# A change to a kernel

A Trainium2 kernel in Tile. Each change is traced through the code before it is run; then its result is given, and at the end why.

## The inputs

From the reference program:

~~~python
D_MODEL = 1024
BATCH = 1
SEQ = 512
DEPTH = 2
M_HEADS = 4
M_HEAD_DIM = 128
M_WIDTH = M_HEADS * M_HEAD_DIM
M_CONV = 4
M_CHUNK = 128
M_INIT = -1e30
ROPE_DIM = 64
ROPE_THETA = 10000.0
S_HEADS = 8
S_HEAD_DIM = ROPE_DIM
S_WIDTH = S_HEADS * S_HEAD_DIM
S_KV_RANK = 256
IDX_HEADS = 4
IDX_DIM = ROPE_DIM
IDX_TOPK_MAX = 256
S_QBLOCK = 64
DA_HEADS = 4
DA_HEAD_DIM = ROPE_DIM
DA_V_DIM = 2 * DA_HEAD_DIM
DA_WIDTH = DA_HEADS * DA_V_DIM
DA_QBLOCK = 128
N_BRANCH = 3
BRANCH_WIDTH = 512
FF_DIM = ((8 * D_MODEL + 3 * 256 - 1) // (3 * 256)) * 256
EPS = 1e-6
_SEG_SIZES = (
    2 * M_WIDTH,
    M_WIDTH,
    M_WIDTH,
    2 * M_HEADS,
    S_WIDTH,
    S_KV_RANK,
    IDX_HEADS * IDX_DIM,
    IDX_DIM,
    IDX_HEADS,
    2 * DA_HEADS * DA_HEAD_DIM,
    2 * DA_HEADS * DA_HEAD_DIM,
    DA_WIDTH,
    N_BRANCH * D_MODEL,
)
IN_COLS = sum(_SEG_SIZES)
EXPAND = 2
D_INNER = EXPAND * D_MODEL
NEG = -1e30
A_WIDTH = D_INNER // 2
POOL_SIZES = (2, 4, 8, 16)
B_GROUPS = 4
def setup_inputs(seed=0):
    out = dict(first_inputs(seed))
    for name, value in second_inputs(seed + 1).items():
        if name != "x":
            out[name + "_2"] = value
    return out
def setup_inputs(seed=0):
    import zlib
    import numpy as np
    out = dict(_drawn_inputs(seed))
    spreads = {}
    factors = {'b_gate': 6.873,
     'mlstm_conv_b': 3.14,
     'mlstm_norm_g': 5.177,
     'dsa_kv_norm_g': 8.0,
     'dsa_q_norm_g': 8.0,
     'dsa_k_norm_g': 8.0,
     'diff_q_norm_g': 4.37,
     'diff_k_norm_g': 4.245,
     'diff_lambda': 4.205,
     'diff_out_norm_g': 3.55,
     'even_norm_2': 7.877,
     'even_pool_scale_2': 8.0,
     'even_bs_2': 8.0,
     'odd_norm_2': 8.0}
    for name, (base, spread) in spreads.items():
        noise = np.random.default_rng([zlib.crc32(name.encode()), seed]).standard_normal(out[name].shape)
        drawn = base * np.exp(spread * noise) if base else spread * noise
        out[name] = __import__('jax').numpy.asarray(drawn.astype(out[name].dtype))
    for name, factor in factors.items():
        out[name] = (out[name] * factor).astype(out[name].dtype)
    return out
~~~

## The kernel

This version passes the check below. Parts that the changes do not touch are left out, as marked.

~~~python
import math
from contextlib import ExitStack
import concourse.bass as bass
import concourse.tile as tile
from concourse import mybir
from concourse._compat import with_exitstack
from concourse.masks import make_identity
FT = mybir.dt.float32
FR = mybir.dt.float32r
AF = mybir.ActivationFunctionType
OP = mybir.AluOpType
AX = mybir.AxisListType
P = 128
D = 1024
T = 512
NT = T // P
KD = D // P
# ... lines 18 to 22 left out
C_MQK, C_MV, C_MO, C_IF, C_SQ, C_CKV, C_IK, C_DQ, C_DK, C_DV, C_G = (
    0, 1024, 1536, 2048, 2056, 2568, 3080, 3148, 3660, 4172, 4684)
SLOTS = 8
NDIL = 3
DILS = (1, 4, 16)
POOLS = (2, 4, 8, 16)
MIXING = ("dq", "dv", "dk", "mo", "mq", "mv", ("gate", 2, 0), "mk", ("gate", 2, 1), "sv", "sk", "sq",
          ("gate", 0, 0), ("gate", 0, 1), ("br", 2), ("gate", 1, 0), ("br", 0), ("gate", 1, 1), ("br", 1))
BRANCHES = [item[1] for item in MIXING if item[0] == "br"]
FREE = "free"
# ... lines 33 to 39 stand in the diff
class Engine:
    def __init__(self, net, eng, name):
        self.net, self.eng, self.name = net, eng, name
    def __getattr__(self, op):
        f = getattr(self.eng, op)
        if not callable(f):
            return f
        def call(*a, **kw):
            self.net.count(self.name, op, a + tuple(kw.values()))
# ... lines 49 to 57 left out
class Stream:
    def __init__(self, net, gen, limit=LIMIT):
        self.net, self.gen, self.limit = net, gen, limit
        self.ready = net.now
        self.done = self.free = False
        self.free_at = self.stored = 0.0
    def advance(self):
        net = self.net
        if self.done or net.now < self.ready or net.behind(self.limit):
            return
        prev, net.cur = net.cur, self
        self.last = (None, 0.0)
        v = next(self.gen, self)
        net.cur = prev
        self.done = v is self
        if (self.done or v == FREE) and not self.free:
            self.free, self.free_at = True, self.ready
# ... lines 75 to 81 left out
        self.at = self.net.now
# ... lines 83 to 88 left out
class Net:
# ... lines 90 to 95 left out
        self.wp = pool("wp")
        self.tp = pool("tp")
        self.pp = pool("pp", space=bass.MemoryType.PSUM)
        self.dp = pool("dp", space=bass.MemoryType.DRAM)
        self.evacs, self.streams, self.outs = [], [], []
        self.segs, self.units = [], []
        self.seg_at = 0
        self.loaded = self.split_upto = self.used = 0
        self.now = 0.0
        self.t = dict.fromkeys(("tensor", "vector", "scalar", "gpsimd", "sync"), 0.0)
        self.cur = self.split_after = self.after_squares = None
        self.slots = {tag: [0.0] * n for tag, n in {**BUFS, **CAPS}.items()}
    def tile(self, pool, shape, tag, bufs, dt=FT):
        self.n += 1
        return pool.tile(list(shape), dt, name=f"{tag}_{self.n}", tag=tag, bufs=bufs)
    def buf(self, tag, shape=(P, T), dt=FT):
        return self.tile(self.tp, shape, tag, BUFS[tag], dt)
    def s4(self, shape=(P, 2, T), dt=FT):
        return self.buf("s4", shape, dt)
    def tmp(self, shape=(P, T)):
        return self.buf("tmp", shape)
# ... lines 117 to 122 left out
    def ps(self, tag, shape=(P, T)):
        return self.tile(self.pp, shape, tag, {"g": 4, "s": 2, "t": 2}[tag])
    def scratch(self):
        return self.tile(self.dp, (NT, P, T), "scr", 48)
    def chunks(self, n):
        out = Chunks()
        for a in range(0, n, 2):
            w = min(2, n - a)
            hi, lo = self.s4((P, w, T), FR), self.s4((P, w, T), FR)
# ... lines 132 to 155 left out
        if s and s.last[0] not in (None, name) and op != "memset":
# ... lines 157 to 165 left out
    def spawn(self, gen, rank=0, limit=LIMIT):
        s = Stream(self, gen, limit)
        s.rank = rank
        self.streams.append(s)
        self.streams.sort(key=lambda s: s.rank)
        return s
    def evac(self, gen):
        s = Stream(self, gen, 1e9)
        s.ready += LAG
        self.evacs.append(s)
        return s
    def run(self, gens, width):
        gens, live = list(gens), []
        while gens or live:
            live = [s for s in live if not s.done]
            if gens and len(live) < width:
                live.append(Stream(self, gens.pop(0)))
            for s in live:
                s.advance()
            yield
    def advance(self):
        for s in list(self.evacs):
            s.advance()
        self.evacs = [s for s in self.evacs if not s.done]
        self.feed()
        for s in list(self.streams):
            s.advance()
        self.streams = [s for s in self.streams if not s.done]
    def idle(self):
        assert self.now < 1e7, "stuck"
        self.now += 60.0
        self.t["tensor"] = max(self.t["tensor"], self.now)
        self.advance()
    def wait(self, *handles):
# ... lines 200 to 203 left out
    def until(*handles):
        while not all(h.over() for h in handles):
            yield
    def can(self, tag, n=1):
        return sum(t <= self.now for t in self.slots[tag]) >= n
    def grab(self, tag, n=1):
        for _ in range(n):
            self.slots[tag].remove(min(self.slots[tag]))
    def take(self, **need):
        while not all(self.can(tag, n) for tag, n in need.items()):
            yield
        for tag, n in need.items():
            self.grab(tag, n)
# ... lines 217 to 219 left out
    def give(self, tag, n=1, store=False):
        at = (self.cur.ready if self.cur else self.now) + (LOAD if store else 0.0)
        self.slots[tag] += [at] * n
    def hold(self, tag, n=1):
        while not self.can(tag, n):
            self.idle()
        self.grab(tag, n)
    def store(self, dst, src):
        s = self.cur
        ready = s.ready
        self.nc.sync.dma_start(dst, src)
        s.stored = s.ready
        s.ready = ready
    def want(self, key, w, r0, nk, c0, n, parts=None):
        step = max(1, 1024 // n)
        first = len(self.units)
        for k in range(0, nk, step):
            kn = min(step, nk - k)
            rows = w[r0 + k * P:r0 + (k + kn) * P, :]
            at, srcs = 0, []
# ... lines 240 to 249 stand in the diff
            self.nc.sync.dma_start(raw[:, :, at:at + width], src)
        u[3] = (raw, self.arrive)
        self.loaded += 1
    def split_unit(self):
        nc = self.nc
        u = self.units[self.split_upto]
        self.grab("w")
# ... lines 257 to 277 stand in the diff
        name, u0, u1 = self.segs[self.seg_at]
        assert name == key, (name, key)
        self.seg_at += 1
        n = self.units[u0][2]
        no = NT if side == "A" else -(-n // P)
        at = [(u, j) for u in range(u0, u1) for j in range(self.units[u][1])]
        nk = len(at)
        assert nk == len(x), (key, nk, len(x))
        ks, os, full = range(nk), range(no), slice(0, T)
        if order == "halves":
            a, b = slice(0, T // 2), slice(T // 2, T)
            steps = [(o, k, a) for k in ks for o in os] + [(o, k, b) for o in os for k in ks]
        elif order == "pair":
# ... lines 291 to 293 left out
        else:
            cut = next((k for k in ks if at[k][0] >= u0 + 2), nk)
# ... lines 296 to 298 left out
        ps, handles, begun = {}, {}, set()
        for q, (o, k, t) in enumerate(steps):
            u, j = at[k]
            if before:
                self.wait(*(before[o:o + 1] if side == "A" else before[t.start // P:t.stop // P]))
# ... lines 304 to 309 left out
            while self.split_upto <= u or self.now < self.units[u][4]:
                self.idle()
            if ready:
                self.wait(ready[k])
            wh, wl = self.units[u][3][j]
            xh, xl = x[k]
            s = slice(o * P, min((o + 1) * P, n) if side == "B" else (o + 1) * P)
            if side == "A":
                out, ops = ps[o][:, :n], ((xh[:, s], wh), (xh[:, s], wl), (xl[:, s], wh))
            else:
                out = ps[o][:s.stop - s.start, t]
                ops = ((wh[:, s], xh[:, t]), (wh[:, s], xl[:, t]), (wl[:, s], xh[:, t]))
            for p, (a, b) in enumerate(ops):
                nc.tensor.matmul(out, a, b, start=(k == 0 and p == 0), stop=(k == nk - 1 and p == 2))
            if last_of_unit[u] == q:
                self.used = u + 1
                self.slots["w"].append(self.now + LAG)
            if last_of_out[o] == q:
                handles[o] = self.evac(evac(o, ps[o]))
# ... lines 329 to 334 stand in the diff
    def rstd(self, ss, n, count):
        nc = self.nc
        ms = self.small(n)
        nc.vector.tensor_scalar(ms, ss, 1.0 / count, EPS, op0=OP.mult, op1=OP.add)
        r = self.small(n)
        nc.gpsimd.tensor_tensor(r, ms, self.nhalf[:, :n], op=OP.pow)
        return r
    def gains(self, src1d):
        self.hold("pt", 2)
        gb = [self.buf("pt") for _ in range(2)]
# ... lines 345 to 350 left out
    def columns(self, src2d, rows, dst):
        nc = self.nc
        yield from self.take(tmp=1)
        t = self.tmp((P, P))
        nc.sync.dma_start(t[:rows, :], src2d)
        yield from self.step(t=1)
# ... lines 357 to 367 left out
    def ld(self, src, shape=(P, NT, P)):
# ... lines 369 to 372 left out
        self.nc.scalar.activation(dst, ps, AF.Tanh, scale=0.5)
        yield
        self.nc.vector.scalar_tensor_tensor(dst, dst, 1.0, ps, op0=OP.add, op1=OP.mult)
        yield FREE
    def setup(self):
# ... lines 378 to 381 left out
        self.x, arrive = [], []
# ... lines 383 to 405 left out
        self.xh = cp.tile([P, KD, T], FR, name="xh")
        self.xl = cp.tile([P, KD, T], FR, name="xl")
        self.xT = [(self.xh[:, k, :], self.xl[:, k, :]) for k in range(KD)]
# ... lines 409 to 412 left out
        self.normed = [self.evac(self.norm_tile(i, gb)) for i in range(NT)]
# ... lines 414 to 425 left out
        self.last = cp.tile([P, P], FT, name="last")
        nc.gpsimd.memset(self.last, 0.0)
        nc.gpsimd.affine_select(self.last, self.last, pattern=[[0, P]], compare_op=OP.not_equal, fill=1.0,
                                base=-(P - 1), channel_multiplier=1)
# ... lines 430 to 432 left out
        yield from self.take(tmp=2)
# ... lines 434 to 465 left out
    def out_tile(self, i, gb, ss):
        nc = self.nc
        x = self.x[i]
        yield from self.take(tmp=2)
        xn = [self.tmp(), self.tmp()]
        cols = [slice(hf * T, (hf + 1) * T) for hf in range(2)]
# ... lines 472 to 489 left out
    def rope(self, out3, z3, c2, s2, h, t2):
        nc = self.nc
        s4 = s2.rearrange("p (o t d) -> p o t d", o=1, t=2).to_broadcast([P, h, 2, 32])
# ... lines 493 to 498 left out
        yield from self.take(tmp=2)
# ... lines 500 to 513 left out
    def pair_load(self, scr, pair, tag="ld"):
# ... lines 515 to 518 left out
        yield from self.take(t=1)
# ... lines 520 to 525 left out
    def pair_setup(self, heads, pair, q, k, v):
        yield from self.take(ld=3, y=1, qk=2)
        nq, nk = self.pair_load(q, pair), self.pair_load(k, pair)
        vn = self.pair_load(v, pair)
# ... lines 530 to 536 left out
    def pair_over(self, y, scr, pair):
        self.give("ld")
        self.give("qk", 2)
        yield
        self.store(scr[:, :, pair * P:(pair + 1) * P].rearrange("i p c -> p i c"), y)
        self.give("y", store=True)
# ... lines 543 to 547 left out
    def two_scores(self, w, qs, ks, i):
        ps = self.ps("s"), self.ps("s")
        ts = slice(i * P, (i + 1) * P)
        for n, (a, b) in enumerate(((0, 0), (0, 1), (1, 0))):
            for c in range(2):
                hp = slice(c * 64, c * 64 + 64)
                eng = self.nc.tensor if c == 0 else self.nc.tensor.eng
                eng.matmul(ps[c][:, :w], qs[hp, a, ts], ks[hp, b, :w], start=(n == 0), stop=(n == 2))
        return ps
    def softmax(self, ps, w, bias, scale, total):
        nc = self.nc
        s = self.buf("s")
        m = self.small(1)
        nc.vector.tensor_tensor_reduce(s[:, :w], ps[:, :w], bias, -scale, BIG, op0=OP.add, op1=OP.min, accum_out=m)
        nc.scalar.activation(s[:, :w], s[:, :w], AF.Exp, bias=m, scale=-1.0, accum_out=total)
        return s
    def transpose_probs(self, p, w):
        yield from self.take(t=1)
        tr = self.transposed([p[:, j * P:(j + 1) * P] for j in range(w // P)])
        self.give("s")
        pt = self.buf("pt")
# ... lines 569 to 576 stand in the diff
        self.give("t")
        self.give("tmp")
    def indexer(self, iq, ik, iw, out):
        nc = self.nc
        def part(i, pair):
            w = (i + 1) * P
            yield from self.take(s=2, S=2)
            rs = []
            for ps in self.two_scores(w, iq[pair], ik, i):
                rs.append(self.buf("s"))
                nc.scalar.activation(rs[-1][:, :w], ps[:, :w], AF.Relu)
                self.give("S")
            yield
            if pair == 0:
                out.append(self.tile(self.tp, (P, w), f"tk{i}", 1))
            while len(out) < i:
# ... lines 593 to 605 left out
        yield from self.run([part(i, pair) for i in range(1, NT) for pair in range(2)], 2)
    def topk(self, score, out):
        nc = self.nc
        for wk in score:
# ... lines 610 to 614 left out
            nc.vector.tensor_scalar(wk, wk, -3.35e38, NEG, op0=OP.is_gt, op1=OP.mult)
            yield
        out += [self.tri] + score
    def dsa(self, q, k, v, bias, out):
        nc = self.nc
        heads = {}
        def part(pair, i):
            while pair not in heads:
                yield
            qs, ks, vn, y = heads[pair]
            w = (i + 1) * P
            yield from self.take(s=2, S=2)
            tot = self.small(2)
            pr = []
            for c, ps in enumerate(self.two_scores(w, qs, ks, i)):
                pr.append(self.softmax(ps, w, bias[i], 0.125, tot[:, c:c + 1]))
                self.give("S")
# ... lines 632 to 655 stand in the diff
        items = [setup(0)]
        for pair in range(4):
            ps = parts(pair)
            if pair < 3:
                ps.insert(len(ps) // 2, setup(pair + 1))
            items += ps
        yield from self.run(items, width)
    def diff(self, q, k, v, lamn, gout, out):
        nc = self.nc
        heads = {}
        def part(h, i):
            while h not in heads:
                yield
            qs, ks, vn, y = heads[h]
            w = (i + 1) * P
            yield from self.take(s=2, S=2)
            tot = self.small(2)
            pr = []
# ... lines 674 to 685 left out
            pt = yield from self.transpose_probs(pr[0], w)
            yield
            yield from self.take(t=1)
            yp = self.ps("t")
# ... lines 690 to 707 left out
        yield from self.take(tmp=2, pad=1)
# ... lines 709 to 712 left out
        nc.scalar.activation(y, ps, AF.Identity, bias=cb[:, j:j + 1], scale=cw[:, 3, j:j + 1])
# ... lines 714 to 719 left out
        nc.scalar.activation(th, y, AF.Tanh, scale=0.5)
# ... lines 721 to 726 left out
    def gates_if(self, gt, c, b, ct):
        nc = self.nc
        f = gt[:, :, 4:8]
        S = (P, NT, 4)
# ... lines 731 to 733 left out
        nc.scalar.activation(e, a, AF.Exp, scale=-1.0)
# ... lines 735 to 747 left out
        yield from self.step(t=1)
        ps = self.ps("t")
# ... lines 750 to 753 left out
        yield from self.step(t=1, tmp=1)
# ... lines 755 to 917 left out
    def project(self, key, src, scale, after=None, ready=None):
# ... lines 919 to 925 left out
        handles, sums = None, [None] * NT
        for half in range(2):
            c = slice(half * T, (half + 1) * T)
            xo = [None] * NT
            def load(i, half=half, c=c, xo=xo):
                yield from self.until(*old_h[half][i:i + 1])
                if after:
                    yield from self.until(*(ready or []))
                    xo[i] = x[i][:, c]
                else:
                    yield from self.take(tmp=1)
                    xo[i] = self.tmp()
                nc.sync.dma_start(xo[i], old[i][:, c])
                yield
            loads = [self.evac(load(i)) for i in range(NT)]
            def evac(i, ps, half=half, c=c, xo=xo, loads=loads):
                yield from self.until(loads[i])
                t = xo[i]
                nc.vector.scalar_tensor_tensor(t, ps, scale, t, op0=OP.mult, op1=OP.add)
                yield FREE
                self.store(new[i][:, c], t)
                if not after:
                    self.give("tmp", store=True)
                elif half == 0:
                    sums[i] = self.tile(self.tp, (P, 2), "sums", 5)
                    yield from self.take(tmp=1)
                    nc.scalar.activation(self.tmp(), t, AF.Square, accum_out=sums[i][:, 0:1])
                    self.give("tmp")
                else:
                    yield from after(i, sums[i])
            handles = new_h[half] = self.gemm((key, half), src, evac, "A", "whole" if half else "split", ready=ready)
        return handles
    def plan(self):
        ins, want = self.ins, self.want
        for li in range(2):
# ... lines 961 to 964 left out
            cols = {"dq": C_DQ, "dk": C_DK, "dv": C_DV, "mq": C_MQK, "mk": C_MQK + T, "mv": C_MV, "mo": C_MO, "sq": C_SQ}
# ... lines 966 to 978 left out
            for f0, fn in FF_PARTS:
# ... lines 980 to 983 left out
                for half in range(2):
                    want((("down", f0), half), ins["w_down"][li], f0 * P, fn, half * T, T)
        w, wo = ins["even_w_in_2"][0], ins["even_w_out_2"][0]
        for half in range(2):
            want(("v", half), w, 0, KD, 3 * D + half * T, T)
        for g in range(2):
            want(("u", g), w, 0, KD, 2 * D + g * T, T)
            want(("gb", g), w, 0, KD, 4 * D + g * T, T)
        for half in range(2):
            want(("oe0", half), wo, D, KD, half * T, T)
        for g in range(2):
            want(("a", g), w, 0, KD, g * T, T)
            want(("ga", g), w, 0, KD, D + g * T, T)
            for gg in range(2):
                want(("pool", g, gg), ins["even_pool_w_2"][0, g * 2 + gg], 0, 2, 0, 256)
        for half in range(2):
            want(("oe1", half), wo, 0, KD, half * T, T)
# ... lines 1001 to 1011 stand in the diff
                     parts=[((part * NDIL + g) * D + sl * P, P) for g in range(NDIL)])
        for g in range(2):
            for seg in (1, 2, 0, 3):
                want(("d", seg, g), w, 0, KD, o2 + seg * D + g * T, T)
            for half in range(2):
                want(("oo1" if g == 0 else "oo0", half), wo, g * D, KD, half * T, T)
    def layer_consts(self, li):
        nc, ins = self.nc, self.ins
# ... lines 1020 to 1054 left out
        yield from self.take(tmp=2)
# ... lines 1056 to 1059 left out
        pr = self.tmp((P, 2, 64))
        nc.vector.tensor_mul(pr, l4[:, :, 0, :], l4[:, :, 1, :])
        s = self.small(2)
        nc.vector.reduce_sum(s, pr, axis=AX.X)
# ... lines 1064 to 1070 left out
    def layer(self, li):
# ... lines 1072 to 1078 left out
        def evac(i, ps):
            ts = slice(i * P, (i + 1) * P)
            yield from self.take(tmp=2)
            sq = self.tmp()
            ss = self.small(1)
            nat = self.tmp((P, 4, P))
            nc.scalar.activation(sq[:, :256], ps[:, :256], AF.Square, accum_out=ss)
            self.rope(nat[:, 2:4, :].rearrange("p a (b d) -> p (a b) d", d=64),
                      ps[:, 256:].rearrange("p (h d) -> p h d", d=64), self.rc[:, i, :], self.rs[:, i, :], 4,
                      sq[:, 256:].rearrange("p (h d) -> p h d", d=64))
            self.give("tmp")
            r = self.rstd(ss, 1, 256)
            yield
            nc.vector.scalar_tensor_tensor(nat[:, 0:2, :].rearrange("p a b -> p (a b)"), ps[:, :256], r, self.k["gkv"],
                                           op0=OP.mult, op1=OP.mult)
            yield FREE
            yield from self.take(t=1)
            tr = self.transposed([nat[:, j, :] for j in range(4)]).rearrange("p (a t) -> p a t", t=P)
            self.give("tmp")
            self.split(ck_hi[:, :, ts], ck_lo[:, :, ts], tr[:, 0:2, :])
            for pr in range(2):
                self.split(iqs[pr][:, 0, ts], iqs[pr][:, 1, ts], tr[:, 2 + pr, :])
            self.give("t")
# ... lines 1102 to 1105 left out
        def evac(o, ps):
            yield from self.take(tmp=2)
            raw, nat = self.tmp(), self.tmp((P, NT, 2, 64))
            nc.scalar.copy(raw[:76, :], ps[:76, :])
            yield FREE
            yield from self.take(t=1)
            tr = self.ps("t")
            for i in range(NT):
                nc.tensor.transpose(tr[:, i * 76:(i + 1) * 76], raw[:76, i * P:(i + 1) * P], self.ident[:76, :76])
            self.give("tmp")
            yield
            z = tr[:, :NT * 76].rearrange("p (i d) -> p i d", d=76)
            k2 = nat[:, :, 0, :]
            t2 = nat[:, :, 1, :]
            nc.vector.tensor_mul(k2, z[:, :, 0:64], self.rc)
            for a, b in ((0, 32), (32, 0)):
                nc.vector.tensor_mul(t2[:, :, a:a + 32], z[:, :, b:b + 32], self.rs[:, :, a:a + 32])
            nc.vector.tensor_add(k2, k2, t2)
            nc.vector.tensor_copy(t2, k2)
            nc.vector.tensor_scalar(iw, z[:, :, 64:68], 0.0625, None, op0=OP.mult)
            nc.vector.tensor_add(gt, z[:, :, 68:76], self.k["ifb"][:, None, :].to_broadcast([P, NT, 8]))
            self.give("t")
            yield from self.step(t=1)
            tr = self.transposed([nat[:, i].rearrange("p a b -> p (a b)") for i in range(NT)])
            self.give("tmp")
            self.split(iks[:, 0, :], iks[:, 1, :], tr)
            self.give("t")
        h2 = self.gemm("ik", self.xT, evac, "B")
        def heads(name, scr):
            def evac(i, ps):
                yield from self.until(self.k["turn"])
                cg, sg = self.k["rope"][name]
                yield from self.head_norm_rope(ps, cg[:, i, :], sg[:, i, :], scr[i])
            return evac
        def plain(scr):
            def evac(i, ps):
                yield from self.take(tmp=1)
                nat = self.tmp()
                nc.scalar.copy(nat, ps)
                yield FREE
                self.store(scr[i], nat)
                self.give("tmp", store=True)
# ... lines 1148 to 1150 left out
        def out_gate(scr):
            def evac(i, ps):
                yield from self.take(tmp=1)
                og = self.tmp()
                nc.scalar.activation(og, ps, AF.Tanh, scale=0.5)
                yield FREE
                nc.vector.scalar_tensor_tensor(og, og, 1.0, self.k["gm2"], op0=OP.add, op1=OP.mult)
                yield
                self.store(scr[i], og)
                self.give("tmp", store=True)
            return evac
        sk, sv, dq, dk, dv = (self.scratch() for _ in range(5))
        score, bias = [], []
# ... lines 1164 to 1179 left out
        first = {
            "dq": lambda: self.gemm("dq", self.xT, heads("diff_q", dq), "A"),
            "sk": lambda: self.gemm("sk", ckvT, heads("dsa_k", sk), "A", before=h1),
            "dk": lambda: self.gemm("dk", self.xT, heads("diff_k", dk), "A"),
            "sv": lambda: self.gemm("sv", ckvT, plain(sv), "A"),
            "dv": lambda: self.gemm("dv", self.xT, plain(dv), "A"),
            "sq": lambda: self.gemm("sq", self.xT, heads("dsa_q", sq), "A"),
            "mq": lambda: self.gemm("mq", self.xT, convs(0, mq), "B"),
            "mk": lambda: self.gemm("mk", self.xT, convs(1, mk), "B"),
            "mv": lambda: self.gemm("mv", self.xT, plain(mv), "A"),
            "mo": lambda: self.gemm("mo", self.xT, out_gate(mo), "A"),
        }
        def after(names, gen):
            while not all(n in h for n in names):
                yield
            yield from self.until(*(x for n in names for x in h[n]))
            yield from gen
        mixers = {
            2: (yc, self.spawn(after(("dq", "dk", "dv"),
                                     self.diff(dq, dk, dv, self.k["lamn"], self.k["gout"], yc)))),
# ... lines 1200 to 1213 stand in the diff
                self.wait(self.k["all"])
            if item in first:
                h[item] = first[item]()
            elif item[0] == "gate":
                gates[item[1:]] = self.gate(*item[1:])
            else:
                br = item[1]
                mT = self.branch(br, *mixers[br], [gates[br, g] for g in range(2)])
        gb = self.gains(ins["norm_ffn_g"][li])
        self.normed = self.project("out", mT[0], 0.5, lambda i, ss: self.norm_tile(i, gb, ss), mT[1])
        self.dump(f"xm{li}", self.x[0])
        consts = None
        for f0, fn in FF_PARTS:
            hT = self.chunks(fn)
            hh = []
            for g0 in range(0, fn, 4):
# ... lines 1230 to 1241 left out
                first = f0 == g0 == 0
# ... lines 1243 to 1245 left out
            if f0 == 16:
                nxt = ins["norm_mix_g"][1] if li == 0 else ins["even_norm_2"][0]
# ... lines 1248 to 1256 left out
    def gate(self, br, g):
        scr = self.scratch()
        def evac(o, ps):
            yield from self.take(tmp=1)
            th = self.tmp()
            j = br * KD + g * 4 + o
            self.nc.scalar.activation(th, ps, AF.Tanh, bias=self.k["bg"][:, j:j + 1], scale=0.5)
            yield FREE
            self.store(scr[o], th)
            self.give("tmp", store=True)
        return scr, self.gemm(("gate", br, g), self.xT, evac, "B")
    def branch(self, br, yT, hy, gates):
        nc = self.nc
        first, last = br == BRANCHES[0], br == BRANCHES[-1]
        out, handles = [None] * KD, []
# ... lines 1272 to 1278 left out
        def load_gate(j):
            scr, hg = gates[j // 4]
# ... lines 1281 to 1287 left out
        for g in range(2):
            def evac(o, ps, g=g):
                j = g * 4 + o
                multiplied.pass_one()
                yield from self.until(ht[j])
                acc = self.acc[j]
                t = acc if first else th[j]
                nc.vector.scalar_tensor_tensor(t, th[j], 1.0, ps, op0=OP.add, op1=OP.mult)
                yield FREE
                if last:
                    nc.vector.tensor_add(t, acc, t)
                    yield
                    if j >= 6:
                        yield from self.until(multiplied)
                    if j % 2 == 0:
                        self.outs_s4 = self.s4(dt=FR), self.s4(dt=FR)
                    out[j] = [a[:, j % 2, :] for a in self.outs_s4]
                    self.split(*out[j], t)
                elif not first:
                    nc.vector.tensor_add(acc, acc, t)
                self.give("tmp")
# ... lines 1309 to 1314 left out
    def even(self):
        nc, ins = self.nc, self.ins
        v = [self.s4((P, D)) for _ in range(NT)]
        hv = []
        for half in range(2):
            def evac(i, ps, half=half):
                nc.scalar.copy(v[i][:, half * T:(half + 1) * T], ps)
                yield FREE
# ... lines 1323 to 1380 left out
        for g in range(2):
# ... lines 1382 to 1415 left out
            hp = self.gemm(("a", g), self.xT, evac_a, "B")
            hg = self.gemm(("ga", g), self.xT, evac_ga, "B")
            for gg in range(2):
                grp = g * 2 + gg
                def evac_p(o, ps, grp=grp, gg=gg, sg=sg, hg=hg):
                    cc = grp * 2 + o
                    yield from self.until(hg[gg * 2 + o])
                    t = sg[gg * 2 + o]
                    nc.vector.scalar_tensor_tensor(t, ps, psc[:, cc:cc + 1], t, op0=OP.mult, op1=OP.mult)
                    yield FREE
                    self.split(*y[cc], t)
                    self.give("tmp")
                hy += self.gemm(("pool", g, gg), pooled[gg * 2:gg * 2 + 2], evac_p, "B",
                                ready=hp[gg * 2:gg * 2 + 2])
        gb = self.gains(ins["odd_norm_2"][0])
        self.normed = self.project("oe1", y, 0.5, lambda i, ss: self.norm_tile(i, gb, ss), hy)
        self.dump("xe", self.x[0])
    def odd(self):
        nc, ins = self.nc, self.ins
        scale = P ** -0.5
# ... lines 1436 to 1455 stand in the diff
                sg = self.tmp()
# ... lines 1457 to 1463 stand in the diff
            half, o = divmod(sl, 4)
            cs = slice(o * P, (o + 1) * P)
            yield from self.until(*ready)
            yield from self.take(ld=3, y=1, mk=1, bias=1)
            v = [self.ld(vs[g][half][:, :, cs].rearrange("i (q r) c -> (i q) r c", r=4) if g else
                         vs[g][half][:, :, cs].rearrange("i p c -> p i c")) for g in range(NDIL)]
            bias = self.lay((P, T))
            for g in range(NDIL):
                slope = float(2.0 ** (-8.0 * (g * SLOTS + sl + 1) / (NDIL * SLOTS)))
                nc.vector.tensor_scalar(bias[:, cols[g]], dist[:, cols[g]], -slope / scale, None, op0=OP.mult)
# ... lines 1474 to 1476 left out
            def part(i):
                ts = slice(i * P, (i + 1) * P)
                yield from self.take(s=1, S=1)
# ... lines 1480 to 1505 left out
                pt = self.buf("pt")
# ... lines 1507 to 1510 left out
                yp = self.ps("t")
# ... lines 1512 to 1569 left out
        done, scored = [], []
# ... lines 1571 to 1576 left out
                def evac(o, ps, part=part, st=st):
                    if o == 0:
                        self.split(st[part][0][:, 0, :], st[part][0][:, 1, :], ps)
                    else:
                        nc.scalar.copy(st[part][1][:, o - 1, :].rearrange("p (r q) -> p r q", r=4),
                                       ps.rearrange("p (q r) -> p r q", r=4))
                    yield FREE
# ... lines 1584 to 1593 left out
        for g in range(2):
# ... lines 1595 to 1631 left out
            for seg, ev in ((1, evac_c), (2, evac_x), (0, evac_b), (3, evac_g)):
                if (seg, g) == (3, 0):
                    self.wait(done[-1])
# ... lines 1635 to 1683 left out
def kernel(**inputs):
# ... lines 1685 to 1691 left out
    for n, a in given.items():
        arrays[f"in_{n}_dram"] = a
        ins[n] = nc.dram_tensor(f"in_{n}_dram", a.shape, mybir.dt.from_np(a.dtype), kind="ExternalInput").ap()
# ... lines 1695 to 1699 left out
~~~

## The check

Each version is built for the chip and then run in the instruction-level simulator with its race detector on. The run must end, and the outputs must be finite and agree with the reference within bounds. A version can fail by a data race, a semaphore race, a deadlock, NaN or inf, wrong values, a read of memory that it has not written, or a refusal by the build. The simulator fills memory that was never written with NaN and refuses most reads of bytes that still belong to an earlier tile. Tile gives a tile its slot at its first write; tiles of one tag take their slots in the order in which the code first writes them, while other ready work may be reordered; a deadlock over slots is found when the kernel is built.

## Change 1, to the kernel above

~~~diff
--- before.py
+++ after.py
@@ -33,7 +33,7 @@
 W_BUFS = 4
 RAW_AHEAD = 2
 BUFS = {"s4": 12, "tmp": 7, "s": 4, "pt": 2, "y": 2, "ld": 6, "mc": 2, "pad": 2, "sq": 2, "md": 2, "mk": 2}
-CAPS = {"S": 2, "t": 2, "qk": 4, "t1": 1, "t2": 1, "bias": 1, "yT": 1, "wraw": RAW_AHEAD, "w": W_BUFS}
+CAPS = {"S": 2, "t": 2, "qk": 4, "t1": 1, "t2": 1, "bias": 1, "yT": 1, "wraw": RAW_AHEAD, "w": W_BUFS, "sr": 0}
 LAG = 100.0
 LOAD = 2900.0
 LIMIT = 1200.0
@@ -240,10 +240,43 @@
             for c, width in parts or [(c0, n)]:
                 srcs.append((at, width, rows[:, c:c + width].rearrange("(k p) n -> p k n", p=P)))
                 at += width
-            self.units.append([srcs, kn, n, None, 0.0])
+            self.units.append([srcs, kn, n, None, 0.0, None])
         self.segs.append((key, first, len(self.units)))
+    def want_panel(self, key, w, c0):
+        first, tiles = len(self.units), {}
+        for loaded, summed, used, freed in (
+                ("11", None, "11", ()), ("12", "12", "11", ()), ("22", "22", "11", ()), (None, None, "22", ()),
+                (None, "22", "12", ("22", "12")), ("21", None, "21", ()), (None, "21", "11", ("21", "11"))):
+            for h in range(2):
+                rows = slice(((loaded or "1")[0] == "2") * T + h * 2 * P, ((loaded or "1")[0] == "2") * T + (h + 1) * 2 * P)
+                cols = slice(c0 + ((loaded or "11")[1] == "2") * T, c0 + ((loaded or "11")[1] == "2") * T + T)
+                src = w[rows, cols].rearrange("(k p) n -> p k n", p=P) if loaded else None
+                of = lambda b: (b, h) if b else None
+                self.units.append([[(0, T, src)], 2, T, None, 0.0,
+                                   dict(tiles=tiles, load=of(loaded), add=of(summed), use=(used, h),
+                                        free=[(b, h) for b in freed], added=False)])
+        self.segs.append((key, first, len(self.units)))
+    @staticmethod
+    def raw_tag(block):
+        return "sr" if block[0] in ("11", "12") else "wraw"
+    def can_load(self):
+        u = self.units[self.loaded]
+        if u[5] is None:
+            return self.can("wraw")
+        return u[5]["load"] is None or self.can(self.raw_tag(u[5]["load"]))
     def load_unit(self):
         u = self.units[self.loaded]
+        if u[5]:
+            b = u[5]["load"]
+            if b:
+                tag = self.raw_tag(b)
+                self.grab(tag)
+                raw = self.s4() if tag == "sr" else self.tile(self.wp, (P, 2, T), "wraw", RAW_AHEAD)
+                self.nc.sync.dma_start(raw, u[0][0][2])
+                u[5]["tiles"][b] = (raw, self.arrive)
+            u[3] = (None, self.arrive if b else 0.0)
+            self.loaded += 1
+            return
         self.grab("wraw")
         raw = self.tile(self.wp, (P, u[1], u[2]), "wraw", RAW_AHEAD)
         for at, width, src in u[0]:
@@ -257,21 +290,39 @@
         hi = self.tile(self.wp, (P, u[1], u[2]), "whi", W_BUFS, FR)
         lo = self.tile(self.wp, (P, u[1], u[2]), "wlo", W_BUFS, FR)
         f = lambda t: t.rearrange("p a b -> p (a b)")
-        nc.scalar.activation(f(hi), f(u[3][0]), AF.Copy)
+        if u[5]:
+            self.add_blocks(u[5])
+            raw = u[5]["tiles"][u[5]["use"]][0]
+        else:
+            raw = u[3][0]
+        nc.scalar.activation(f(hi), f(raw), AF.Copy)
+        nxt = self.units[self.split_upto + 1] if self.split_upto + 1 < self.loaded else None
+        if nxt and nxt[5] and self.now >= nxt[3][1]:
+            self.add_blocks(nxt[5])
         self.t["vector"] = max(self.t["vector"], self.t["scalar"] + 60)
-        nc.vector.tensor_sub(f(lo), f(u[3][0]), f(hi).bitcast(FT))
+        nc.vector.tensor_sub(f(lo), f(raw), f(hi).bitcast(FT))
         end = self.t["vector"] + LAG
-        self.slots["wraw"].append(end)
+        if u[5]:
+            for b in u[5]["free"]:
+                self.slots[self.raw_tag(b)].append(end)
+        else:
+            self.slots["wraw"].append(end)
         u[3] = [(hi[:, j, :], lo[:, j, :]) for j in range(u[1])]
         u[4] = end
         self.split_upto += 1
+    def add_blocks(self, sp):
+        if sp["add"] and not sp["added"]:
+            t = sp["tiles"][sp["use"]][0]
+            self.nc.vector.tensor_add(t, t, sp["tiles"][sp["add"]][0])
+            self.t["scalar"] = max(self.t["scalar"], self.t["vector"] + 60)
+        sp["added"] = True
     def feed(self):
         n = len(self.units)
         if self.split_upto < min(n, self.loaded) and self.can("w") and not self.split_after:
             if self.now >= self.units[self.split_upto][3][1] and (
                     self.split_upto <= self.used + 1 or not self.behind()):
                 self.split_unit()
-        if self.loaded < n and self.can("wraw"):
+        if self.loaded < n and self.can_load():
             self.load_unit()
     def gemm(self, key, x, evac, side, order="split", before=None, ready=None):
         nc = self.nc
@@ -329,6 +380,131 @@
                 self.outs.append(handles[o])
             self.advance()
         return [handles[o] for o in os]
+    def x_blocks(self, out):
+        nc = self.nc
+        yield from self.until(*self.normed)
+        q = T // 2
+        block = lambda t, i, k: t.bitcast(FT)[:, (k - 1) * 4:k * 4, (i - 1) * q:i * q]
+        S = (P, 4, q)
+        def keep(name, f):
+            hi, lo = self.s4(S, FR), self.s4(S, FR)
+            nc.scalar.activation(hi, f, AF.Copy)
+            yield
+            nc.vector.tensor_sub(lo, f, hi.bitcast(FT))
+            out[name] = hi, lo
+            yield
+        def difference(i, k):
+            f, g = self.s4(S), self.s4(S)
+            nc.vector.tensor_sub(f, block(self.xh, i, k), block(self.xh, 2, 1))
+            yield
+            nc.vector.tensor_sub(g, block(self.xl, i, k), block(self.xl, 2, 1))
+            yield
+            nc.vector.tensor_add(f, f, g)
+            yield
+            return f
+        def negated_less(f, k):
+            nc.vector.scalar_tensor_tensor(f, f, -1.0, block(self.xh, 1, k), op0=OP.mult, op1=OP.subtract)
+            yield
+            nc.vector.tensor_sub(f, f, block(self.xl, 1, k))
+            yield
+        f = yield from difference(2, 2)
+        yield from keep("s1", f)
+        yield from negated_less(f, 1)
+        yield from keep("s2", f)
+        yield from negated_less(f, 2)
+        yield from keep("s4", f)
+        f = yield from difference(1, 1)
+        yield from keep("s3", f)
+        self.give("sr", 4)
+    def panel(self, key, sx, store):
+        nc = self.nc
+        name, u0, u1 = self.segs[self.seg_at]
+        assert name == key
+        self.seg_at += 1
+        q = T // 2
+        def operand(what, k, t):
+            ts = slice(t * P, (t + 1) * P)
+            if what in sx:
+                return [a[:, k, ts] for a in sx[what]]
+            i, kk = int(what[1]) - 1, int(what[2]) - 1
+            return [a[:, kk * 4 + k, i * q + t * P:i * q + (t + 1) * P] for a in (self.xh, self.xl)]
+        def bank():
+            while len(self.outs) + sum(h is None for h in live) >= 4:
+                h = self.outs.pop(0)
+                while not (h.free and self.now >= h.free_at):
+                    self.idle()
+            live.append(None)
+            return self.ps("g")
+        live = []
+        kept, u = {}, u0
+        a, b, c = [], [], []
+        handles = []
+        def keep(what, ps):
+            def gen(t):
+                yield from self.take(tmp=1)
+                kept[what, t] = self.tmp()
+                nc.scalar.copy(kept[what, t], ps[t])
+                yield FREE
+            return gen
+        def close(what, ps, half, i):
+            def gen(t):
+                y = kept[what, t]
+                if what == "p1":
+                    nc.vector.tensor_add(y, y, ps[t])
+                    self.give("S")
+                else:
+                    nc.vector.scalar_tensor_tensor(y, y, -1.0, ps[t], op0=OP.mult, op1=OP.subtract)
+                yield FREE
+                store(half, i + t, y)
+            return gen
+        def last(t):
+            yield from self.take(tmp=1)
+            y = self.tmp()
+            nc.scalar.copy(y, a[t])
+            yield FREE
+            store(0, 2 + t, y)
+        pending = {}
+        for what, ps, begins, ev in (("a11", a, True, keep("p1", a)), ("s1", b, True, keep("p5", b)),
+                                     ("s2", a, False, keep("r2", a)), ("s4", b, False, close("r2", b, 1, 0)),
+                                     ("s3", a, False, close("p5", a, 1, 2)), ("a12", c, True, close("p1", c, 0, 0)),
+                                     ("a22", a, False, last)):
+            if begins:
+                if ps is c:
+                    self.hold("S", 2)
+                    ps += [self.ps("s"), self.ps("s")]
+                else:
+                    ps += [bank(), bank()]
+            else:
+                for h in pending.pop(id(ps)):
+                    while not h.free:
+                        self.idle()
+            hs = []
+            while what[0] == "s" and what not in sx:
+                self.idle()
+            for h in range(2):
+                while self.split_upto <= u or self.now < self.units[u][4]:
+                    self.idle()
+                for t in range(2):
+                    for j in range(2):
+                        wh, wl = self.units[u][3][j]
+                        xh, xl = operand(what, h * 2 + j, t)
+                        for p, (l, r) in enumerate(((xh, wh), (xh, wl), (xl, wh))):
+                            nc.tensor.matmul(ps[t], l, r, start=(begins and h == j == p == 0),
+                                             stop=(h == j == 1 and p == 2), skip_group_check=True)
+                        if t == 1 and j == 1:
+                            self.used = u + 1
+                            self.slots["w"].append(self.now + LAG)
+                        if h == j == 1:
+                            hs.append(self.evac(ev(t)))
+                            if (ps is a and ev is last) or (ps is b and not begins):
+                                live.pop()
+                                self.outs.append(hs[-1])
+                        self.advance()
+                u += 1
+            pending[id(ps)] = hs
+            if not (ps is b and begins or ps is a and what in ("a11", "s2")):
+                handles += hs
+        return handles
     def split(self, hi, lo, src):
         self.nc.scalar.activation(hi, src, AF.Copy)
         self.nc.vector.tensor_sub(lo, src, hi.bitcast(FT))
@@ -569,8 +745,15 @@
         self.nc.scalar.copy(pt[:, :w], tr[:, :w])
         self.give("t")
         return pt
-    def load_y(self, scr, yT, pair):
+    def load_y(self, scr, yT, pair, transposed):
         yield from self.take(tmp=1)
+        if transposed:
+            t = self.tmp()
+            self.nc.sync.dma_start(t, scr[pair])
+            yield
+            self.split(*yT[pair], t)
+            self.give("tmp")
+            return
         nat = self.pair_load(scr, pair, "tmp")
         yield from self.step(t=1)
         self.split(*yT[pair], self.transposed([nat[:, i, :] for i in range(NT)]))
@@ -632,24 +815,30 @@
             yield
             r = self.small(2)
             nc.vector.reciprocal(r, tot)
+            for c, p in enumerate(pr):
+                nc.vector.tensor_scalar(p[:, :w], p[:, :w], r[:, c:c + 1], None, op0=OP.mult)
+            yield
             yield from self.take(pt=2)
             pts = []
             for p in pr:
                 pts.append((yield from self.transpose_probs(p, w)))
             yield
             yield from self.take(t=1)
-            yp = self.ps("t")
-            for c, pt in enumerate(pts):
-                hp = slice(c * 64, c * 64 + 64)
-                for j in range(i + 1):
-                    nc.tensor.matmul(yp[:, hp], pt[:, j * P:(j + 1) * P], vn[:, j, hp], start=(j == 0), stop=(j == i))
+            yp = self.ps("t", (P, P))
+            for j in range(i + 1):
+                for c, pt in enumerate(pts):
+                    hp = slice(c * 64, c * 64 + 64)
+                    eng = nc.tensor if c == 0 else nc.tensor.eng
+                    eng.matmul(yp[hp, :], vn[:, j, hp], pt[:, j * P:(j + 1) * P], start=(j == 0), stop=(j == i))
             self.give("pt", 2)
-            for c in range(2):
-                hp = slice(c * 64, c * 64 + 64)
-                nc.scalar.activation(y[:, i, hp], yp[:, hp], AF.Copy, scale=r[:, c:c + 1])
+            nc.scalar.copy(y[:, i, :], yp)
             self.give("t")
             if i == NT - 1:
-                yield from self.pair_over(y, out, pair)
+                self.give("ld")
+                self.give("qk", 2)
+                yield
+                self.store(out[pair], y.rearrange("p i c -> p (i c)"))
+                self.give("y", store=True)
         yield from self.attend(lambda pair: self.pair_setup(heads, pair, q, k, v),
                                lambda pair: [part(pair, i) for i in range(NT)], 4)
     def attend(self, setup, parts, width):
@@ -1001,11 +1190,10 @@
         w, wo = ins["odd_w_in_2"][0], ins["odd_w_out_2"][0]
         o1 = 3 * NDIL * D
         o2 = o1 + D
-        for g in range(NDIL):
-            for half in range(2):
-                want(("ov", g, half), w, 0, KD, (2 * NDIL + g) * D + half * T, T)
         for half in range(2):
             want(("gc", half), w, 0, KD, o1 + half * T, T)
+        for g in range(NDIL):
+            self.want_panel(("ov", g), w, (2 * NDIL + g) * D)
         for sl in range(SLOTS):
             for part in range(2):
                 want(("qk", sl, part), w, 0, KD, 0, NDIL * P,
@@ -1200,14 +1388,14 @@
             0: (ya, self.spawn(after(("hg", "mq", "mk", "mv", "mo"), self.mlstm(mq, mk, mv, mo, c, ct, b, ya)), -1)),
             1: (yb, self.spawn(after(("sq", "sk", "sv", "top"), self.dsa(sq, sk, sv, bias, yb)), 4)),
         }
-        def load(scr, done, yT):
+        def load(br, scr, done, yT):
             yield from self.until(done)
             yield from self.take(yT=1)
             yT += self.chunks(4)
-            yield from self.run([self.load_y(scr, yT, pair) for pair in range(4)], 2)
+            yield from self.run([self.load_y(scr, yT, pair, br == 1) for pair in range(4)], 2)
         for br in BRANCHES:
             yT = Chunks()
-            mixers[br] = yT, self.spawn(load(*mixers[br], yT))
+            mixers[br] = yT, self.spawn(load(br, *mixers[br], yT))
         gates = {}
         for item in MIXING:
             if item != "dq":
@@ -1436,20 +1624,10 @@
         dist = self.lay((P, T))
         nc.sync.dma_start(dist, ins["dist"])
         vs = [[self.scratch() for _ in range(2)] for _ in range(NDIL)]
+        gcs = [self.scratch() for _ in range(2)]
         hv = [[], []]
-        first = True
-        for g in range(NDIL):
-            for half in range(2):
-                def evac(i, ps, g=g, half=half):
-                    yield from self.take(tmp=1)
-                    nat = self.tmp()
-                    nc.scalar.copy(nat, ps)
-                    yield FREE
-                    self.store(vs[g][half][i], nat)
-                    self.give("tmp", store=True)
-                hv[half] += self.gemm(("ov", g, half), self.xT, evac, "A", *(("pair", self.normed) if first else ()))
-                first = False
-        gcs = [self.scratch() for _ in range(2)]
+        sx = {}
+        self.spawn(self.x_blocks(sx))
         for half in range(2):
             def evac(o, ps, half=half):
                 yield from self.take(tmp=1)
@@ -1457,7 +1635,15 @@
                 yield from self.silu2(sg, ps)
                 self.store(gcs[half][o], sg)
                 self.give("tmp", store=True)
-            hv[half] += self.gemm(("gc", half), self.xT, evac, "B")
+            hv[half] += self.gemm(("gc", half), self.xT, evac, "B", *(() if half else ("halves", self.normed)))
+        for g in range(NDIL):
+            def put(half, i, t, g=g):
+                self.store(vs[g][half][i], t)
+                self.give("tmp", store=True)
+            h = self.panel(("ov", g), sx, put)
+            hv[0] += h
+            hv[1] += h
+        del sx
         ycs = [self.scratch() for _ in range(2)]
         cols = (slice(0, 256), slice(256, 384), slice(384, 512))
         def slot(sl, qk, ready, scored):
~~~

### Trace

1. Hunks in order.
 - CAPS gains "sr": 0.
 - Units gain a sixth field. `want_panel` adds 14 units per panel, and `can_load`, `load_unit`, `split_unit` and `add_blocks` serve them (tags "s4", "wraw", "whi", "wlo").
 - `x_blocks` and `panel` are new: s4 tiles, PSUM "g" and "s", tmp.
 - `load_y` gains a transposed path.
 - `dsa` normalises p, then writes yp by partition halves, and stores y as `out[pair]`.
 - The plan puts "gc" before "ov". `load` passes br. `odd` runs gc, then three panels.

2. Algebra of the panel. Write A for x and B for W.
 - `difference(2,2)` gives s1 = A22−A21. `negated_less(f,1)` gives s2 = A21−A22−A11. `negated_less(f,2)` gives s4 = A11+A22−A21−A12. s3 = A11−A21.
 - Weights by step: B11; B11+B12; B11+B12+B22; B22; B12+B22; B21; then all four blocks summed.
 - a after a11 is A11B11, kept as p1. b after s1 is kept as p5. a after s2 is kept as r2.
 - After s4, −r2−b = A11B12 + A12B22 = C12, stored at (1, 0+t). Correct.
 - After s3, −p5−a = A21B12 + A22B22 = C22, at (1, 2+t). Correct.
 - p1 + A12B21 = C11, at (0, t). After a22, a = A21B11 + A22B21 = C21, at (0, 2+t). Correct.

3. Indices. For h=1, j=1 the k tile is 3. `a[:, kk*4 + k, ...]` for a22 gives tile 7, columns 256 to 511. The unit's rows are 512+256 to 1023 for block "21". These agree. S is (P,4,256), which matches `a[:, k, ts]` with t of 0 or 1.

4. Can the early add corrupt the current split? `self.add_blocks(nxt[5])` is emitted between the hi copy and `tensor_sub(f(lo), f(raw), ...)`.
 - Unit (11,h1): next is (12,h0), which adds into tile 11 h0, while raw is 11 h1.
 - Unit (12,h0), whose raw is 11 h0: next adds into 11 h1.
 - Unit (12,h1), raw 11 h1: next (22,h0) adds into 11 h0, whose lo is already emitted.
 - The unit using (22,h1): next adds 22 h0 into 12 h0.
 - The unit using (21,h1): next adds 21 h0 into 11 h0.
 - The alternation of h always separates the two tiles, and `added` stops a second add. `self.split_upto + 1 < self.loaded` makes sure that the tile exists.

5. s4 slots, 12 of them.
 - `x_blocks` keeps 8 (four hi/lo pairs). Its f and g have their last reads emitted before `self.give("sr", 4)`.
 - The blocks 11 and 12 take 4, and 8+4 = 12.
 - Panel 2's block 11 waits for the frees of 12 at step five, and its block 12 for those of 11 at step seven. Each free is appended after the last reader is emitted.
 - wraw has 2: both halves of 22 hold them until step five, then 21 takes them. Loading 21 needs only earlier splits, so no cycle appears.
 - Even's chunks have been read by the oe1 matmuls before `until(*self.normed)` passes.

6. Loading order. "sr" starts at 0, so loading stops at the first ov unit. The gc units come earlier in the plan, and `odd` issues gc first, so names agree at `assert name == key`. `x_blocks` advances as a stream during gc or during `self.idle()`, so the first panel unit is released.

7. gc in "halves" order: four units of two k tiles stay resident until the second half, and W_BUFS is 4. `before` covers `t.start // P:t.stop // P`, which are token tiles 0–1, then 2–3. That closes it.

8. PSUM of the panel. a and b take two "g" banks each and c takes two "s" banks.
 - `start` is set only at h=j=p=0 of a step that begins a tile, so the later steps add onto set bits. The PSUM page says that a synchronised read in mid-group is allowed.
 - Each resuming step pops `pending` and idles until `h.free`, so the read is emitted before the next matmul, and Tile orders the pair.
 - Next panel: outs holds b0,b1,a0,a1. Two are popped for the new a and two for the new b, so at most four banks are live.
 - `hold("S", 2)` is matched by two `give("S")`.

9. Is `kept["r2", t]` written before close reads it? s4 waits only on b's pending, not on r2's. The r2 evacuation is queued before s4's matmuls and needs tmp.
 - Held by then: p1 two, p5 two, so r2 makes six of seven.
 - The previous panel's last two are given back at the a22 evacuation plus 2900. A step of 24 matmuls with 512 columns takes about 5 µs by the TensorE page's warm gap, so they return before p1 is kept, or soon after.
 - s4's own 24 matmuls give further margin. Gives per panel are 2+2+2+2 against 8 taken. No missing key is found.

10. Operand rules. `close` has one PSUM input, ps, beside SBUF y. Every hi and lo of `keep` is written as FR by activation or tensor_sub, as the fp32r matmul operands are elsewhere. The differences read bitcast views of xh and xl, all in SBUF. c is closed by `tensor_add(y, y, ps[t])`, also one PSUM input.

11. dsa. p has queries on partitions, so `r[:, c:c+1]` is the right scalar, and it follows `reciprocal(r, tot)`.
 - pt block j has keys on partitions, vn[:, j, hp] has keys on partitions, so yp[hp, :] is 64 dims by 128 queries.
 - c=0 writes quadrants 0–1 and c=1 quadrants 2–3 of one bank. Does c=1's start clear c=0's partial sum? The PSUM page clears per bank × written quadrant, so no. All K are 128, so both share the row tile; that page lets different column tiles use one bank together.
 - An output starting at partition 64 is a legal column tile. pt and yp are fp32; vn's dtype stands in left-out lines, and the old call paired the same two tiles. How the group check treats the two interleaved halves cannot be seen; the skipped check is used only in `panel`.

12. Layout handover. y.rearrange gives dims × 512 tokens in `out[pair]`, a [P,T] slice of scratch. `load_y` with br == 1 loads the same slice and splits it without a transpose. Branches 0 and 2 keep the old path, and diff still calls `pair_over`. The gives of ld, qk and y equal those of `pair_over`.

13. Readiness of vs: `hv[0]` and `hv[1]` both receive all eight closing handles per panel, and all twelve (half, i) pairs over three panels at two tiles each are stored: (1,0..1), (1,2..3), (0,0..1), (0,2..3). Every scratch tile is written.

14. Weighing. No fault was followed to a failure. Rounding grows by the cancellations of the seven-product form but stays at fp32 scale, since hi and lo are kept for both operands. The riskiest new access is the in-place sum beside the current split, closed by the h alternation in `for h in range(2)`. What remains open is the group check's view of yp's interleaved halves and the timing-based r2 order. The forecast is a pass.

Verdict before the run: it passes the check (chance of passing: 75 in 100).

### Result

The version passed the check. It also gave the right result on a Trainium2 chip.

## Why change 1 passed

A near version deadlocked:

~~~text
DeadlockException: Deadlock detected!
Tile s4_4136_19582 (needed by I-19593, InstTensorTensor from kernel.py::49) is waiting for a slot of tag 's4' of pool 'tp' (bufs=12); all of that tag's slots are held by s4_4098_19337, s4_4099_19338, s4_4102_19398, s4_4103_19399, s4_4113_19473, s4_4114_19478, s4_4115_19480, s4_4116_19481, s4_4118_19488, s4_4119_19493, s4_4126_19522, s4_4135_19581.
Tile g_4142_19624 (needed by I-19639, InstMatmult from kernel.py::49) is waiting for a slot of tag 'g' of pool 'pp' (bufs=4); all of that tag's slots are held by g_4117_19483, g_4122_19506, g_4128_19528, g_4141_19623.
[cut]
~~~

From that version to this one:

~~~diff
--- before.py
+++ after.py
@@ -34,5 +34,5 @@
 RAW_AHEAD = 2
 BUFS = {"s4": 12, "tmp": 7, "s": 4, "pt": 2, "y": 2, "ld": 6, "mc": 2, "pad": 2, "sq": 2, "md": 2, "mk": 2}
-CAPS = {"S": 2, "t": 2, "qk": 4, "t1": 1, "t2": 1, "bias": 1, "yT": 1, "wraw": RAW_AHEAD, "w": W_BUFS, "sr": 4}
+CAPS = {"S": 2, "t": 2, "qk": 4, "t1": 1, "t2": 1, "bias": 1, "yT": 1, "wraw": RAW_AHEAD, "w": W_BUFS, "sr": 0}
 LAG = 100.0
 LOAD = 2900.0
@@ -416,4 +416,5 @@
         f = yield from difference(1, 1)
         yield from keep("s3", f)
+        self.give("sr", 4)
     def panel(self, key, sx, store):
         nc = self.nc
~~~

The easiest break was over tag `s4`, 12 slots. `x_blocks` keeps four hi/lo pairs (8 tiles), and the panel blocks 11 and 12 take 4 more. While `s3` is made, `f` is also alive: 6 kept tiles, `f`, and the new hi and lo, so 9. With the 4 blocks that is 13.

The near version started with `"sr": 4`, so `can_load` let blocks into `s4` while `x_blocks` was unfinished. Its message lists 12 holders. Likely they are the pairs 4098/4099, 4102/4103 and 4115/4116, the loads 4113, 4114, 4118 and 4119, `f` as 4126, and the hi of `s3` as 4135. The waiting `s4_4136_19582`, needed by an InstTensorTensor, is then its lo, written by `nc.vector.tensor_sub(lo, f, hi.bitcast(FT))`. That instruction also reads `f`, so `f` cannot go first. The line on tag `g` shows a matmul waiting for a bank as well; the rest of the message is cut, so what kept the four loads and those banks from leaving first is not shown.

`"sr": 0` with `self.give("sr", 4)` after `keep("s3", f)` puts every block load behind that lo. Nine slots suffice until then; `f` then goes, and 8 + 4 = 12 fits. The rule (slots granted in order of first write, `bufs=12`) comes from the task's account of Tile and the message. The result on the chip was right as well.

The trace in hindsight. Steps 5 and 6 decided it: 8 kept plus 4 blocks fill 12, and "sr" starting at 0 holds the loads back until the last reads of `f` are emitted. Step 5 did not write down the moment that matters, the nine tiles alive while `s3` is made, but its line about "last reads emitted before" the give covers it. Step 11 left open how the group check treats the two interleaved halves of `yp`, and left vn's dtype to lines that are not printed; step 9 rested the r2 order partly on timing. The check and the chip run settle these for this version.

To carry over. When a new use shares a full slot tag with a stream that is still making tiles, count the peak including the temporary that the last write still reads, and check that the permit for the new use is given only after that write is emitted.
